# Weight-block loads split into two half-block DMAs, each with its own arrival semaphore and release condition

A Trainium2 kernel in raw Bass, reviewed for correctness before it was run.

## The reference

~~~python
import jax, jax.numpy as jnp
from jax import lax
import numpy as np
D_MODEL = 1024
BATCH = 1
SEQ = 256
DEPTH = 2
DEC_BATCH = 8
DEC_SEQ = 4
PAST_LEN = 2048
PAGE_SIZE = 128
N_MEM = 256
D_CONV = D_MODEL // 2
CONV_K = 3
LRU_WIDTH = D_MODEL // 2
LRU_BLOCKS = 8
LRU_BLOCK = LRU_WIDTH // LRU_BLOCKS
LRU_CONV_K = 4
LRU_C = 8.0
ATT_HEADS = 4
ATT_HEAD_DIM = 128
ATT_WIDTH = ATT_HEADS * ATT_HEAD_DIM
N_BRANCH = 3
D_FF = 2816
IN_SPLITS = [D_CONV, D_CONV, D_CONV, LRU_WIDTH, LRU_WIDTH, ATT_WIDTH, N_BRANCH * D_MODEL]
IN_COLS = sum(IN_SPLITS)
IN_OFFSETS = [int(v) for v in np.cumsum(IN_SPLITS)[:-1]]
DN_ALPHA = (2.0 * DEPTH) ** 0.25
DN_BETA = (8.0 * DEPTH) ** -0.25
LN_EPS = 1e-5
kernel_name = "hybrid_conv_rglru_memattn_decoder_step"
def _layernorm(x, g, b):
    xf = x.astype(jnp.float32)
    mu = jnp.mean(xf, axis=-1, keepdims=True)
    var = jnp.mean(jnp.square(xf - mu), axis=-1, keepdims=True)
    y = (xf - mu) * lax.rsqrt(var + LN_EPS) * g.astype(jnp.float32) + b.astype(jnp.float32)
    return y.astype(x.dtype)
def _swiglu(x, wg, wu, wd):
    return (jax.nn.silu(x @ wg) * (x @ wu)) @ wd
def _causal_dwconv(u, buf, w):
    k = w.shape[0]
    t = u.shape[1]
    ext = jnp.concatenate([buf.astype(u.dtype), u], axis=1)
    y = ext[:, 0:t] * w[0]
    for j in range(1, k):
        y = y + ext[:, j:j + t] * w[j]
    return y, ext[:, t:]
def _block_diag(x, w):
    xs = x.reshape(x.shape[:-1] + (LRU_BLOCKS, LRU_BLOCK))
    return jnp.einsum('btnk,nkj->btnj', xs, w).reshape(x.shape)
def _lin_combine(c1, c2):
    a1, b1 = c1
    a2, b2 = c2
    return a1 * a2, a2 * b1 + b2
def _rg_lru(xc, h0, wa, ba, wx, bx, lam):
    r = jax.nn.sigmoid((_block_diag(xc, wa) + ba).astype(jnp.float32))
    i = jax.nn.sigmoid((_block_diag(xc, wx) + bx).astype(jnp.float32))
    log_a = -LRU_C * r * jax.nn.softplus(-lam.astype(jnp.float32))
    a = jnp.exp(log_a)
    b = jnp.sqrt(-jnp.expm1(2.0 * log_a)) * (i * xc.astype(jnp.float32))
    a_cum, b_cum = lax.associative_scan(_lin_combine, (a, b), axis=1)
    h = a_cum * h0.astype(jnp.float32)[:, None, :] + b_cum
    return h.astype(xc.dtype), h[:, -1].astype(h0.dtype)
def _mixer(x, k_mem, v_mem, conv_buf, lru_buf, h0, w_in, conv_w, conv_out,
           lru_conv_w, lru_conv_b, lru_wa, lru_ba, lru_wx, lru_bx, lru_lambda,
           lru_out, att_out, w_o):
    bsz, t, _ = x.shape
    z = x @ w_in
    cv, cb, cc, lx, lg, q, gl = jnp.split(z, IN_OFFSETS, axis=-1)
    u, new_conv = _causal_dwconv(cc * cv, conv_buf, conv_w)
    y_conv = (cb * u) @ conv_out
    xc, new_lru_buf = _causal_dwconv(lx, lru_buf, lru_conv_w)
    xc = xc + lru_conv_b
    h, h_last = _rg_lru(xc, h0, lru_wa, lru_ba, lru_wx, lru_bx, lru_lambda)
    y_lru = (h * jax.nn.gelu(lg)) @ lru_out
    qh = q.reshape(bsz, t, ATT_HEADS, ATT_HEAD_DIM)
    s = jnp.einsum('bthd,bmhd->bhtm', qh, k_mem).astype(jnp.float32) * (ATT_HEAD_DIM ** -0.5)
    p = jax.nn.softmax(s, axis=-1).astype(x.dtype)
    o = jnp.einsum('bhtm,bmhd->bthd', p, v_mem).reshape(bsz, t, ATT_WIDTH)
    y_att = o @ att_out
    g = jax.nn.sigmoid(gl).reshape(bsz, t, N_BRANCH, D_MODEL)
    merged = g[:, :, 0] * y_conv + g[:, :, 1] * y_lru + g[:, :, 2] * y_att
    return merged @ w_o, new_conv, new_lru_buf, h_last
def _layer(x, k_mem, v_mem, conv_buf, lru_buf, h0, W):
    (ln1_g, ln1_b, ln2_g, ln2_b, ln3_g, ln3_b,
     ffn1_wg, ffn1_wu, ffn1_wd, ffn2_wg, ffn2_wu, ffn2_wd,
     w_in, conv_w, conv_out, lru_conv_w, lru_conv_b, lru_wa, lru_ba, lru_wx, lru_bx,
     lru_lambda, lru_out, att_out, w_o) = W
    x = _layernorm(DN_ALPHA * x + 0.5 * _swiglu(x, ffn1_wg, ffn1_wu, ffn1_wd), ln1_g, ln1_b)
    m, new_conv, new_lru_buf, h_last = _mixer(
        x, k_mem, v_mem, conv_buf, lru_buf, h0, w_in, conv_w, conv_out,
        lru_conv_w, lru_conv_b, lru_wa, lru_ba, lru_wx, lru_bx, lru_lambda,
        lru_out, att_out, w_o)
    x = _layernorm(DN_ALPHA * x + m, ln2_g, ln2_b)
    x = _layernorm(DN_ALPHA * x + 0.5 * _swiglu(x, ffn2_wg, ffn2_wu, ffn2_wd), ln3_g, ln3_b)
    return x, new_conv, new_lru_buf, h_last
def setup_inputs(seed: int = 0) -> dict:
    key = jax.random.key(seed)
    ks = jax.random.split(key, 40)
    f32 = jnp.float32
    nrm = lambda k, shape, s: jax.random.normal(k, shape, f32) * s
    d = DEPTH
    u = jax.random.uniform(ks[0], (d, LRU_WIDTH), f32, 0.9, 0.999)
    a0 = u ** (1.0 / LRU_C)
    lru_lambda = jnp.log(a0) - jnp.log1p(-a0)
    return {
        "x_prompt": nrm(ks[1], (BATCH, SEQ, D_MODEL), 1.0),
        "x_sample": nrm(ks[2], (DEC_BATCH, DEC_SEQ, D_MODEL), 1.0),
        "cache_mem_k": nrm(ks[3], (d, DEC_BATCH, N_MEM, ATT_HEADS, ATT_HEAD_DIM), 1.0),
        "cache_mem_v": nrm(ks[4], (d, DEC_BATCH, N_MEM, ATT_HEADS, ATT_HEAD_DIM), DN_BETA),
        "state_conv": nrm(ks[5], (d, DEC_BATCH, CONV_K - 1, D_CONV), 1.0),
        "state_lru_conv": nrm(ks[6], (d, DEC_BATCH, LRU_CONV_K - 1, LRU_WIDTH), 1.0),
        "state_lru_h": nrm(ks[7], (d, DEC_BATCH, LRU_WIDTH), 0.5),
        "mem_prompt": nrm(ks[8], (BATCH, N_MEM, D_MODEL), 1.0),
        "ln1_g": 1.0 + nrm(ks[9], (d, D_MODEL), 0.02),
        "ln1_b": nrm(ks[10], (d, D_MODEL), 0.02),
        "ln2_g": 1.0 + nrm(ks[11], (d, D_MODEL), 0.02),
        "ln2_b": nrm(ks[12], (d, D_MODEL), 0.02),
        "ln3_g": 1.0 + nrm(ks[13], (d, D_MODEL), 0.02),
        "ln3_b": nrm(ks[14], (d, D_MODEL), 0.02),
        "ffn1_wg": nrm(ks[15], (d, D_MODEL, D_FF), D_MODEL ** -0.5),
        "ffn1_wu": nrm(ks[16], (d, D_MODEL, D_FF), D_MODEL ** -0.5),
        "ffn1_wd": nrm(ks[17], (d, D_FF, D_MODEL), DN_BETA * D_FF ** -0.5),
        "ffn2_wg": nrm(ks[18], (d, D_MODEL, D_FF), D_MODEL ** -0.5),
        "ffn2_wu": nrm(ks[19], (d, D_MODEL, D_FF), D_MODEL ** -0.5),
        "ffn2_wd": nrm(ks[20], (d, D_FF, D_MODEL), DN_BETA * D_FF ** -0.5),
        "w_in": nrm(ks[21], (d, D_MODEL, IN_COLS), D_MODEL ** -0.5),
        "conv_w": nrm(ks[22], (d, CONV_K, D_CONV), CONV_K ** -0.5),
        "conv_out": nrm(ks[23], (d, D_CONV, D_MODEL), DN_BETA * D_CONV ** -0.5),
        "lru_conv_w": nrm(ks[24], (d, LRU_CONV_K, LRU_WIDTH), LRU_CONV_K ** -0.5),
        "lru_conv_b": nrm(ks[25], (d, LRU_WIDTH), 0.02),
        "lru_wa": nrm(ks[26], (d, LRU_BLOCKS, LRU_BLOCK, LRU_BLOCK), LRU_BLOCK ** -0.5),
        "lru_ba": nrm(ks[27], (d, LRU_WIDTH), 0.02),
        "lru_wx": nrm(ks[28], (d, LRU_BLOCKS, LRU_BLOCK, LRU_BLOCK), LRU_BLOCK ** -0.5),
        "lru_bx": nrm(ks[29], (d, LRU_WIDTH), 0.02),
        "lru_lambda": lru_lambda,
        "lru_out": nrm(ks[30], (d, LRU_WIDTH, D_MODEL), DN_BETA * LRU_WIDTH ** -0.5),
        "w_k_mem": nrm(ks[31], (d, D_MODEL, ATT_WIDTH), D_MODEL ** -0.5),
        "w_v_mem": nrm(ks[32], (d, D_MODEL, ATT_WIDTH), DN_BETA * D_MODEL ** -0.5),
        "att_out": nrm(ks[33], (d, ATT_WIDTH, D_MODEL), DN_BETA * ATT_WIDTH ** -0.5),
        "w_o": nrm(ks[34], (d, D_MODEL, D_MODEL), DN_BETA * D_MODEL ** -0.5),
    }
def reference(x_prompt, x_sample, cache_mem_k, cache_mem_v, state_conv, state_lru_conv,
              state_lru_h, mem_prompt, ln1_g, ln1_b, ln2_g, ln2_b, ln3_g, ln3_b,
              ffn1_wg, ffn1_wu, ffn1_wd, ffn2_wg, ffn2_wu, ffn2_wd, w_in, conv_w,
              conv_out, lru_conv_w, lru_conv_b, lru_wa, lru_ba, lru_wx, lru_bx,
              lru_lambda, lru_out, w_k_mem, w_v_mem, att_out, w_o):
    dt = x_prompt.dtype
    bp = x_prompt.shape[0]
    weights = (ln1_g, ln1_b, ln2_g, ln2_b, ln3_g, ln3_b,
               ffn1_wg, ffn1_wu, ffn1_wd, ffn2_wg, ffn2_wu, ffn2_wd,
               w_in, conv_w, conv_out, lru_conv_w, lru_conv_b, lru_wa, lru_ba, lru_wx, lru_bx,
               lru_lambda, lru_out, att_out, w_o)
    xp = x_prompt
    xs = x_sample
    p_k, p_v, p_conv, p_lconv, p_h = [], [], [], [], []
    s_conv, s_lconv, s_h = [], [], []
    for l in range(DEPTH):
        W = tuple(w[l] for w in weights)
        k_mem = (mem_prompt @ w_k_mem[l]).reshape(bp, N_MEM, ATT_HEADS, ATT_HEAD_DIM)
        v_mem = (mem_prompt @ w_v_mem[l]).reshape(bp, N_MEM, ATT_HEADS, ATT_HEAD_DIM)
        conv0 = jnp.zeros((bp, CONV_K - 1, D_CONV), dt)
        lconv0 = jnp.zeros((bp, LRU_CONV_K - 1, LRU_WIDTH), dt)
        h0 = jnp.zeros((bp, LRU_WIDTH), dt)
        xp, nc, nl, nh = _layer(xp, k_mem, v_mem, conv0, lconv0, h0, W)
        p_k.append(k_mem)
        p_v.append(v_mem)
        p_conv.append(nc)
        p_lconv.append(nl)
        p_h.append(nh)
        xs, sc, sl, sh = _layer(xs, cache_mem_k[l], cache_mem_v[l], state_conv[l],
                                state_lru_conv[l], state_lru_h[l], W)
        s_conv.append(sc)
        s_lconv.append(sl)
        s_h.append(sh)
    return (xp, xs,
            jnp.stack(p_k), jnp.stack(p_v), jnp.stack(p_conv), jnp.stack(p_lconv), jnp.stack(p_h),
            jnp.stack(s_conv), jnp.stack(s_lconv), jnp.stack(s_h))
_drawn_inputs = setup_inputs
def setup_inputs(seed=0):
    import zlib
    import numpy as np
    out = dict(_drawn_inputs(seed))
    spreads = {}
    factors = {'cache_mem_k': 8.0, 'cache_mem_v': 8.0, 'lru_ba': 8.0, 'lru_bx': 7.072, 'att_out': 3.443}
    for name, (base, spread) in spreads.items():
        noise = np.random.default_rng([zlib.crc32(name.encode()), seed]).standard_normal(out[name].shape)
        drawn = base * np.exp(spread * noise) if base else spread * noise
        out[name] = __import__('jax').numpy.asarray(drawn.astype(out[name].dtype))
    for name, factor in factors.items():
        out[name] = (out[name] * factor).astype(out[name].dtype)
    return out
~~~

## The kernel before

This version passed the check below.

Parts that the change does not touch are left out, as marked.

~~~python
from contextlib import ExitStack
import concourse.bass as bass
from concourse import mybir
F32 = mybir.dt.float32
F32R = mybir.dt.float32r
ALU = mybir.AluOpType
ACT = mybir.ActivationFunctionType
AX_X = mybir.AxisListType.X
P = 128
HEAD = 128
BC = 256
GELU_C = 0.7978845608028654
GELU_A = 0.044715
ATANH_TERMS = 9
PITCH, SHIFT = 352, 24
WARM_NARROW, WARM_WIDE = 8, 8
ENDS_ON_ACT = 5
ROW_NAMES = ("ln1_g", "ln1_b", "ln2_g", "ln2_b", "ln3_g", "ln3_b", "conv_w", "lru_conv_w", "lru_conv_b",
             "lru_ba", "lru_bx", "lru_lambda")
FILLS = (((("k", 0, 0), ("k", 0, 1), ("v", 0, 0), ("v", 0, 1)), (("k", 1, 0),), (("k", 1, 1),)),
         ((("v", 1, 0), ("v", 1, 1)), (), ()))
def halves(K):
    cut = 4 if K > 4 else 2
    return ((0, cut), (cut, K))
class Plan:
    def __init__(self, L, KF, KB):
# ... lines 27 to 29 left out
        for l in range(L):
            at = {}
            gaps = {"F1": before, "Z": FILLS[l][0], "F2": FILLS[l][1]}
            for name, sizes in (("F1", [8] * KF), ("D1", down * 4), ("Z", [8] * 12), ("B", [8, KB] * 12),
                                ("O", [8] * 4), ("F2", [8] * KF), ("D2", down * 4)):
                fills = gaps.get(name, ())
                if name in gaps and (l, name) != (0, "F1"):
                    self.fills.append([(len(self.size) + 1 + 2 * i, f) for i, f in enumerate(fills)])
                at[name] = len(self.size) + len(fills)
                self.size += [8] * len(fills) + list(sizes)
# ... lines 40 to 42 left out
        self.fills.append([])
        for k, (n, (kind, l, _)) in enumerate(fill for gap in self.fills for fill in gap):
            self.done[l, kind] = k + 1
            self.index[n] = k
    def fills_done(self, l, kind):
        return self.done[l, kind]
    def old_half(self, n, h):
        cut = halves(self.size[n - 2])[0][1]
        return int(halves(self.size[n])[h][1] > cut)
class Order:
    def __init__(self, eng, sem):
# ... lines 54 to 62 left out
def hybrid_decoder_step(nc, I, O, dims):
    L, NS, TS, TP, M, D, FF, CK, LK, AH = dims
    T = TP + NS * TS
    DC = LW = D // 2
    KD = D // P
    KB = DC // P
    KF = FF // P
    NT = TP // P
    MT = M // P
    assert LW == DC == AH * HEAD and TP == M == BC and KF % 2 == 0 and KD == 8 and KB == 4 and L == len(FILLS)
    ALPHA = (2.0 * L) ** 0.25
    EPS = 1e-5
    SCALE = HEAD ** -0.5
    CG, LG_ = CK - 1 + TS, LK - 1 + TS
    CX, LX = CK - 1 + TP + NS * CG, LK - 1 + TP + NS * LG_
    CO, LO = CX - (CK - 1), LX - (LK - 1)
    CS, LS = TP + CK - 1, TP + LK - 1
    DK = (8, 8, KF - 16)
    PAIRS_F, PAIRS_D = KF // 2, KD // 2
    plan = Plan(L, KF, KB)
    NB = len(plan.size)
    ROWS, r = {}, 0
    for name, n in zip(ROW_NAMES, (KD,) * 6 + (CK * KB, LK * KB, KB, KB, KB, KB)):
        ROWS[name] = r
        r += n
    NPR = r
    NSC, NSL = NS * (CK - 1), NS * (LK - 1)
    NST = NSC + NSL + NS
    C_PC, C_PL, C_PH = 0, CK - 1, CK - 1 + LK - 1
    C_SC = C_PH + 1
    C_SL = C_SC + NSC
    C_SH = C_SL + NSL
    NCOL = C_SH + NS
    with ExitStack() as ctx:
        def sb(name, shape, dt=F32):
            return ctx.enter_context(nc.sbuf_tensor(name, shape, dt))
        def sem(name):
            return ctx.enter_context(nc.semaphore(name))
        raw = sb("raw", [P, 2, 8, BC])
        whi = sb("whi", [P, 2, 8, T], F32R)[:, :, :, 0:BC]
        wlo = sb("wlo", [P, 2, 8, T], F32R)[:, :, :, 0:BC]
# ... lines 104 to 124 left out
        KV, BATCH = AH * M, NS // 2
        kv_more = sb("kv_more", [P, 2, KV])
        POOL_WORDS = 2 * KB * LX + 2 * KB * T + KB * T * 2 + KB * CX + 2 * KB * LX
# ... lines 128 to 134 left out
            if len(dims) == 2:
                v = v.rearrange("p (a b) -> p a b", a=dims[0])
            elif len(dims) == 3:
                v = v.rearrange("p (a b c) -> p a b c", a=dims[0], b=dims[1])
            return v
        o = 0
        lxe = view(o, KB, LX); o += KB * LX
        o_xc = o
        xc = view(o, KB, LX); o += KB * LX
        lgb = view(o, KB, T); o += KB * T
        q = view(o, KB, T); o += KB * T
        o_cv = o
        cv = view(o, KB, T); o += KB * T
        cb = view(o, KB, T); o += KB * T
        cve = view(o, KB, CX); o += KB * CX
        o_t2 = o
        t2 = view(o, KB, LX); o += KB * LX
        t3 = view(o, KB, LX); o += KB * LX
        tg = view(o_xc, 2, T)
        t1 = lxe
        u = y[:, :, :].rearrange("p k t -> p (k t)")[:, 0:KB * CX].rearrange("p (k t) -> p k t", k=KB)
        kv = [kv_more[:, e, :] for e in range(2)] + [view(o_cv + e * KV, KV) for e in range(2)]
        assert BATCH == 4 and 2 * KV <= 2 * KB * T + KB * CX and KV == MT * AH * HEAD
        kv_k = [t.rearrange("p (h m) -> p h m", h=AH) for t in kv]
        kv_v = [t.rearrange("p (t c) -> p t c", t=MT) for t in kv]
        a = o_t2
        pr = view(a, NT, M); a += NT * M
        prt = view(a, MT, TP); a += MT * TP
        spr = view(a, M); a += M
        sov = view(a, P); a += P
        assert a <= o_t2 + 2 * KB * LX
        GROUP = NS * TS
        SPREAD = NS * AH * GROUP
        assert GROUP == 32 and 2 * KV + SPREAD <= 2 * KB * T + KB * CX and SPREAD <= KB * LX and SPREAD <= KB * T
        qz_flat = view(o_cv + 2 * KV, SPREAD)
        pz_flat = [view(0, SPREAD), view(2 * KB * LX, SPREAD)]
        qz = qz_flat.rearrange("p (b h c) -> p b h c", b=NS, h=AH)
        pz = [t.rearrange("p (b h c) -> p b h c", b=NS, h=AH) for t in pz_flat]
        a = 0
        th = view(a, 2, T); a += 2 * T
        sg = view(a, 2, T); a += 2 * T
        hf = view(a, 2, T); a += 2 * T
        sums = view(a, 2, 2, T); a += 4 * T
        sq = view(a, 2, T); a += 2 * T
        mean = view(a, T); a += T
        msq = view(a, T); a += T
        var = view(a, T); a += T
        lnv = view(a, T); a += T
        rstd = view(a, T); a += T
        mem = view(a, KD, M); a += KD * M
        raw_first = view(a, 2, T + 2); a += 2 * (T + 2)
        memh, meml = hh[:, 0:KD, 0:M], hl[:, 0:KD, 0:M]
        ps = ctx.enter_context(nc.psum_tensor("ps", [P, 8, 512], F32))
        raw_full = [sem("raw_full0"), sem("raw_full1")]
        first_in = [sem("first_in0"), sem("first_in1"), sem("first_in2")]
        second_in = sem("second_in")
        first_hi, first_lo = sem("first_hi"), sem("first_lo")
        warm_ready = sem("warm_ready")
        hi_ready, lo_ready, pe_half, drained = sem("hi_ready"), sem("lo_ready"), sem("pe_half"), sem("drained")
        x_in = [sem("x_in0"), sem("x_in1"), sem("x_in2"), sem("x_in3")]
        mem_in, pts_in, sts_in, bd_in = sem("mem_in"), sem("pts_in"), sem("sts_in"), sem("bd_in")
        consts, bd_zero = sem("consts"), sem("bd_zero")
        mem_hi, mem_lo = sem("mem_hi"), sem("mem_lo")
        x_full, xh_ready, x_ready = sem("x_full"), sem("xh_ready"), sem("x_ready")
        k_out, v_out, col_out, y_out = sem("k_out"), sem("v_out"), sem("col_out"), sem("y_out")
        der_exp, der_abs = sem("der_exp"), sem("der_abs")
        ffn_tanh, ffn_hi, h_ready = sem("ffn_tanh"), sem("ffn_hi"), sem("h_ready")
        summed, sq_ready, stats_psum = sem("summed"), sem("sq_ready"), sem("stats_psum")
        mean_ready, msq_ready, var_ready, rstd_ready = sem("mean_ready"), sem("msq_ready"), sem("var_ready"), sem("rstd_ready")
        centred, normed, y_last = sem("centred"), sem("normed"), sem("y_last")
        fill_out = sem("fill_out")
        gy_hi, gy_ready, scaled_first, first_ready = (
            sem("gy_hi"), sem("gy_ready"), sem("scaled_first"), sem("first_ready"))
        tile_done, y_tail = sem("tile_done"), sem("y_tail")
        dve_order = sem("dve_order")
        a_full, a_hi, conv_done = sem("a_full"), sem("a_hi"), sem("conv_done")
        xc_ready, bd_psum, bd_tanh = sem("xc_ready"), sem("bd_psum"), sem("bd_tanh")
        g_sq, g_in, g_tanh, lru_t, lru_sqrt, lru_d = sem("g_sq"), sem("g_in"), sem("g_tanh"), sem("lru_t"), sem("lru_sqrt"), sem("lru_d")
        b_full, b_hi, b_ready = sem("b_full"), sem("b_hi"), sem("b_ready")
        gate_tanh, added, m_hi, m_ready = sem("gate_tanh"), sem("added"), sem("m_hi"), sem("m_ready")
        col_ready = sem("col_ready")
        kv_in = [sem("kv_in0"), sem("kv_in1"), sem("kv_in2"), sem("kv_in3")]
        kv_used = sem("kv_used")
        qz_zero, qz_ready, s_negmax, s_exp, s_prob, spt_psum, pz_zero, pz_ready, sov_ready, so_psum = (
            sem("qz_zero"), sem("qz_ready"), sem("s_negmax"), sem("s_exp"), sem("s_prob"), sem("spt_psum"),
            sem("pz_zero"), sem("pz_ready"), sem("sov_ready"), sem("so_psum"))
        sc_psum, p_negmax, p_exp, p_prob, prt_psum, prt_ready = (
            sem("sc_psum"), sem("p_negmax"), sem("p_exp"), sem("p_prob"), sem("prt_psum"), sem("prt_ready"))
        pv_psum, c_hi, c_ready = sem("pv_psum"), sem("c_hi"), sem("c_ready")
        block = ctx.enter_context(nc.Block())
        def samples(v, start, width, lo, hi):
            return v[:, :, start:start + NS * width].rearrange("p k (b w) -> p k b w", w=width)[:, :, :, lo:hi]
        def own_columns(v):
            step = AH * GROUP + TS
            return bass.AP(v.tensor, v.offset, [v.ap[0], [step, NS], [GROUP, AH], [1, TS]])
        def tokens(v):
            return v[:, :, TP:T].rearrange("p k (b w) -> p k b w", w=TS)
        def fill_source(f):
            kind, l, c = f
            return I["w_k_mem" if kind == "k" else "w_v_mem"][l, c]
        def gap(q):
            return plan.fills[q]
        def gains(l, ln):
            r = ROWS[f"ln{ln + 1}_g"]
            return pts[:, l, r:r + 2 * KD].rearrange("p (c k) -> p k c", c=2)
        splits = [q for q in range(3 * L) if gap(q)]
        def third(n, q):
            return n + (4 if gap(q) else 3)
        def z_number(l, j):
            fills = len(gap(3 * l))
            return plan.at[l]["Z"] - fills + j + min(j, fills)
        def z_blocks(l):
            fills = gap(3 * l)
            for j in range(12):
                yield z_number(l, j), j, None
                if j < len(fills):
                    yield fills[j][0], None, fills[j][1]
        @block.sync
        def _(sp):
            def load(n, s, src):
                sp.wait_ge(lo_ready, 2 * n - 2)
                sp.dma_start(raw[:, s, 0:src.shape[1], :], src).then_inc(raw_full[s], 16)
            def fills(gap):
                for n, f in gap:
                    load(n, n % 2, fill_source(f))
            for l in range(L):
                at = plan.at[l]
                def ffn(k, f0, d0, gap):
                    if l == 0 and k == 1:
                        src = I["ffn1_wg"][0, 0]
                        for c, full in enumerate((*first_in, raw_full[0])):
                            sp.dma_start(raw[:, 0, 2 * c:2 * c + 2, :], src[:, 2 * c:2 * c + 2, :]).then_inc(full, 16)
                        src = I["ffn1_wu"][0, 0]
                        for (k0, k1), full in zip(halves(KD), (second_in, raw_full[1])):
                            sp.dma_start(raw[:, 1, k0:k1, :], src[:, k0:k1, :]).then_inc(full, 16)
                    else:
                        n = f0 - len(gap)
                        load(n, n % 2, I[f"ffn{k}_wg"][l, 0])
                        fills(gap)
                        load(f0 + 1, (f0 + 1) % 2, I[f"ffn{k}_wu"][l, 0])
                    with sp.Fori(1, PAIRS_F) as i:
                        for s, w in enumerate((f"ffn{k}_wg", f"ffn{k}_wu")):
                            load(f0 + 2 * i + s, (f0 + s) % 2,
                                 I[w][l, bass.ds(i, 1)].rearrange("o p k n -> p (o k) n"))
                    for b in range(3 * PAIRS_D):
                        j, c = divmod(b, 3)
                        load(d0 + b, (d0 + b) % 2, I[f"ffn{k}_wd"][l, j][:, 8 * c:8 * c + DK[c], :])
                ffn(1, at["F1"], at["D1"], gap(3 * l - 1) if l else ())
                for n, j, f in z_blocks(l):
                    load(n, n % 2, I["w_in"][l, j] if f is None else fill_source(f))
                for b, w in enumerate(("conv_out", "lru_out", "att_out")):
                    for i in range(PAIRS_D):
                        n = at["B"] + 8 * b + 2 * i
                        load(n, n % 2, I["w_in"][l, 12 + 4 * b + i])
                        load(n + 1, (n + 1) % 2, I[w][l, i])
                for j in range(PAIRS_D):
                    load(at["O"] + j, (at["O"] + j) % 2, I["w_o"][l, j])
                ffn(2, at["F2"], at["D2"], gap(3 * l + 1))
            for p in range(PAIRS_D - 1):
                sp.wait_ge(x_full, KD * (3 * L - 1) + min(2 * p + 2, ENDS_ON_ACT))
                if 2 * p + 2 > ENDS_ON_ACT:
                    sp.wait_ge(y_last, 2 * p + 2 - ENDS_ON_ACT)
                sp.dma_start(O["y"][:, 2 * p:2 * p + 2, :], x[:, 2 * p:2 * p + 2, :]).then_inc(y_out, 16)
            sp.wait_ge(k_out, 16 * L)
            sp.wait_ge(v_out, 16 * L)
            sp.wait_ge(col_out, 16 * L)
            sp.wait_ge(y_out, 16 * PAIRS_D)
        @block.gpsimd
        def _(pool_e):
            g = nc.gpsimd
            g.memset(ident[:, :], 0.0).then_inc(consts, 1)
            pool_e.wait_ge(consts, 1)
            g.affine_select(out=ident[:, :], in_=ident[:, :], compare_op=ALU.not_equal, fill=1.0, base=0,
                            pattern=[[-1, P]], channel_multiplier=1).then_inc(consts, 1)
            g.memset(ones[:, :], 1.0 / D).then_inc(consts, 1)
            for i, c in enumerate((4.0, 2.0, 4.0)):
                g.memset(eps[:, i:i + 1], EPS * c * c).then_inc(consts, 1)
            g.memset(junk[:, :], 1.0).then_inc(consts, 1)
            g.memset(bd[:, :, :, :], 0.0).then_inc(bd_zero, 1)
            pool_e.wait_ge(bd_zero, 1)
            pool_e.wait_ge(x_ready, KD)
            g.dma_start(pts[:, :, :], I["params"]).then_inc(pts_in, 16)
            pool_e.wait_ge(h_ready, 3)
            g.dma_start(sts[:, :, :, :], I["states"]).then_inc(sts_in, 16)
            g.dma_start(mem[:, :, :], I["mem"]).then_inc(mem_in, 16)
            for l in range(L):
                if l > 0:
                    pool_e.wait_ge(bd_psum, l * 8)
                for j, w in enumerate(("lru_wa", "lru_wx")):
                    for e in range(2):
                        h = P // 2
                        g.dma_start(bd[e * h:(e + 1) * h, j, :, e * h:(e + 1) * h],
                                    I[w][l].rearrange("(k e) a b -> e a k b", e=2)[e]).then_inc(bd_in, 16)
                pool_e.wait_ge(fill_out, plan.fills_done(l, "k"))
                g.dma_start(O["p_mem_k"][l], kt[:, :, :]).then_inc(k_out, 16)
                pool_e.wait_ge(fill_out, plan.fills_done(l, "v"))
                g.dma_start(O["p_mem_v"][l], vt[:, :, :]).then_inc(v_out, 16)
                for b in range(2 * NS):
# ... lines 333 to 350 left out
        def _(pe):
# ... lines 352 to 360 left out
            def stream(n, s, K, operand, bank, start=True, stop=True, ready=None):
                for h, (k0, k1) in enumerate(halves(K)):
                    pe.wait_ge(lo_ready, 2 * n + h + 1)
                    for k in range(k0, k1):
                        if ready is not None:
                            ready(k)
# ... lines 367 to 372 left out
            def first_blocks(n):
                for s, k in ((s, k) for s in range(2) for k in range(KD)):
# ... lines 375 to 378 left out
                    if s == 0 and k % 2 == 0:
                        pe.wait_ge(lo_ready if k % 4 else first_lo, k // 4 + 1)
                    for h, (k0, _) in enumerate(halves(KD)):
                        if s == 1 and k == k0:
                            pe.wait_ge(lo_ready, 2 * (n + s) + h + 1)
                    for t in range(2):
                        out = ps[:, 2 * s + t, 0:T]
# ... lines 386 to 395 left out
            def early_block(n, q, blocks, behind_first):
                s = n % 2
                pe.wait_ge(drained, n - blocks)
                for h, (k0, k1) in enumerate(halves(KD)):
                    pe.wait_ge(lo_ready, 2 * n + h + 1)
                    for k in range(k0, k1):
                        pe.wait_ge(gy_ready, (KD + 1) * q + k + 2)
                        for t in range(2):
# ... lines 404 to 415 left out
            def fill(n, f):
                s, bank = n % 2, 6
                pe.wait_ge(fill_out, plan.index[n])
                for h, (k0, k1) in enumerate(halves(KD)):
                    pe.wait_ge(lo_ready, 2 * n + h + 1)
                    for k in range(k0, k1):
                        for t in range(2):
                            out, c = ps[:, bank + t, 0:BC], slice(t * P, (t + 1) * P)
# ... lines 424 to 430 left out
            def last_block(n, K, operand, bank, start, l, ln, blocks):
                q, s, fills = 3 * l + ln, n % 2, gap(3 * l + ln)
                def stat(kind, tile, first=False, last=False):
                    return mm(ps[:, 4 + kind, 0:T], ones[:, :], tile, start=first, stop=last)
                cut = halves(K)[0][1]
                for t in range(2):
                    for k in range(K):
                        if t == 0 and k in (0, cut):
                            pe.wait_ge(lo_ready, 2 * n + (k > 0) + 1)
                        if t == 1 and k == K - 1:
                            for kind in range(2):
# ... lines 442 to 463 left out
            for l in range(L):
                at = plan.at[l]
                def ffn(f, f0, d0, ln):
                    def pair(i):
                        for s in range(2):
                            n = f0 + 2 * i + s
                            pe.wait_ge(drained, n - 1)
                            stream(n, (f0 + s) % 2, KD, x_tiles, 2 * s)
                    if l + f == 0:
                        first_blocks(f0)
                    else:
                        first_of_x(f0 + 1, 3 * l + 2 * f - 1)
                    with pe.Fori(0, PAIRS_F // 2) as i:
                        pair(2 * i + 1)
# ... lines 478 to 489 left out
                def lru_gates(r):
                    pe.wait_ge(xc_ready, l * KB + 2 * r + 2)
                    pe.wait_ge(bd_in, (l + 1) * 64)
                    pe.wait_ge(fill_out, plan.fills_done(0, "v") if l == 0 else plan.fills_done(1, "v"))
                    if r:
                        pe.wait_ge(bd_tanh, l * 8 + 4)
# ... lines 496 to 499 left out
                Z, B = at["Z"], at["B"]
# ... lines 501 to 565 left out
                        prompt_scores(0)
                    if i == 0:
                        pe.wait_ge(conv_done, l + 1)
                    project(0, i)
                for i in range(PAIRS_D):
                    if i > 0:
                        pe.wait_ge(p_exp, l * (NT * AH) + NT * i)
                        prompt_scores(i)
                    gate(1, i)
                    if i == 0:
                        pe.wait_ge(s_prob, l + 1)
                        for m in range(MT):
                            r = nc.tensor.transpose(ps[:, 7, m * P:(m + 1) * P], spr[:, m * P:(m + 1) * P], ident[:, :])
                        r.then_inc(spt_psum, 1)
                    prompt_transposes(i)
                    if i == 0:
                        pe.wait_ge(b_ready, l + 1)
                    project(1, i)
                    if i == 0:
                        pe.wait_ge(pz_ready, MT * (l + 1))
                    prompt_values(i)
                    if i % 2:
                        for b in range(BATCH):
                            sample_values(i // 2 * BATCH + b)
                def sample_outputs(k):
                    if k == KD // 2:
                        pe.wait_ge(sov_ready, l + 1)
                        nc.tensor.transpose(ps[:, 6, HEAD:HEAD + P], sov[:, :], ident[:, :]).then_inc(so_psum, 1)
                for i in range(PAIRS_D):
                    gate(2, i, sample_outputs if i == 0 else None)
                    if i == 0:
                        pe.wait_ge(c_ready, (l + 1) * (AH + 1))
                    project(2, i)
                pe.wait_ge(gate_tanh, (l + 1) * (3 * PAIRS_D))
                for j in range(PAIRS_D):
                    n = at["O"] + j
                    if j > 0:
                        pe.wait_ge(drained, n - 1)
                    if j == 0:
                        stream(n, n % 2, KD, h_tiles(3 * KB), 0,
                               ready=lambda k: pe.wait_ge(m_ready, l * PAIRS_D + k // 2 + 1) if k % 2 == 0 else None)
                    elif j < PAIRS_D - 1:
                        stream(n, n % 2, KD, h_tiles(3 * KB), 2 * (j % 2))
                    else:
                        last_block(n, KD, h_tiles(3 * KB), 2 * (j % 2), True, l, 1, 1)
                ffn(1, at["F2"], at["D2"], 2)
        @block.scalar
        def _(act):
            s_ = nc.scalar
            def split(n, s, k0, k1):
                s_.copy(whi[:, s, k0:k1, :], raw[:, s, k0:k1, :]).then_inc(hi_ready, 1)
            def hi(n, h):
                k0, k1 = halves(plan.size[n])[h]
                if h == 0:
                    act.wait_ge(raw_full[n % 2], 16 * (n // 2 + 1))
                act.wait_ge(pe_half, 2 * (n - 2) + 1 + plan.old_half(n, h))
                split(n, n % 2, k0, k1)
            for c in range(PAIRS_D):
                s_.dma_start(x[:, 2 * c:2 * c + 2, :], I["x"][:, 2 * c:2 * c + 2, :]).then_inc(x_in[c], 16)
            for c in range(PAIRS_D):
                p = slice(2 * c, 2 * c + 2)
                act.wait_ge((*first_in, raw_full[0])[c], 16)
                s_.copy(whi[:, 0, p, :], raw[:, 0, p, :]).then_inc(hi_ready if c % 2 else first_hi, 1)
                act.wait_ge(x_in[c], 16)
                s_.copy(xh[:, p, :], x[:, p, :]).then_inc(xh_ready, 2)
            for (k0, k1), full in zip(halves(KD), (second_in, raw_full[1])):
                act.wait_ge(full, 16)
                split(1, 1, k0, k1)
            def load_ln():
                s_.activation(junk[:, 1:2], junk[:, 0:1], ACT.Ln)
            act.wait_ge(consts, 7)
            for l in range(L):
                at = plan.at[l]
                def ffn(f, f0, d0, ln):
                    q, s = 3 * l + ln, f0 % 2
                    def pair(i, first_of_stage):
                        n = f0 + 2 * i
                        def hi_next(e, h):
                            k0, k1 = halves(KD)[h]
                            if h == 0:
                                act.wait_ge(raw_full[(s + e) % 2], 16 * ((f0 + 2 + e) // 2 + 1) + 16 * i)
                            act.wait_ge(pe_half, 2 * (n + e) + 1 + h)
                            split(n + 2 + e, (s + e) % 2, k0, k1)
                        def gate_tanh_():
                            s_.activation(th[:, :, :], ps[:, 0:2, 0:T], ACT.Tanh, scale=0.5).then_inc(ffn_tanh, 1)
                        if first_of_stage:
                            act.wait_ge(first_ready, 2 * (q - ln + (0 if f == 0 else 2)))
                            s_.activation(th[:, :, :], sg[:, :, :], ACT.Tanh, scale=0.5).then_inc(ffn_tanh, 1)
                            hi_next(1, 0)
                            hi_next(1, 1)
                            write_x(*divmod(3 * l + 2 * f - 1, 3), 0)
                        else:
                            hi_next(0, 0)
                            act.wait_ge(pe_half, 2 * n + 2)
                            gate_tanh_()
                            hi_next(0, 1)
                            hi_next(1, 0)
                            hi_next(1, 1)
                        act.wait_ge(drained, n + 2)
                        s_.copy(hh[:, bass.ds(i * 2, 2), :], hf[:, :, :]).then_inc(ffn_hi, 1)
                        if first_of_stage:
                            write_x(*divmod(3 * l + 2 * f - 1, 3), 1)
                    start = 0
                    if l + f > 0:
                        pair(0, True)
                        start = 1
                    with act.Fori(start, PAIRS_F) as i:
                        pair(i, False)
                    load_ln()
                    for b in range(3 * PAIRS_D - 1):
                        j, c = divmod(b, 3)
                        n = d0 + b
                        if b == 3 * PAIRS_D - 2 and q in splits:
                            memory_hi(q, 2 * (n - 1) + 2)
                        for h in range(2):
                            if n + 2 < NB:
                                hi(n + 2, h)
                        if c == 2:
                            squares(n, j, l, ln)
                    norm(n + 1, l, ln)
                def memory_hi(q, used):
                    act.wait_ge(mem_in, 16 if q == 0 else 32)
                    act.wait_ge(pe_half, used)
                    for h in range(2):
                        c = slice(4 * h, 4 * h + 4)
                        s_.copy(memh[:, c, :], mem[:, c, :]).then_inc(mem_hi, 1)
                def squares(n, j, l, ln):
                    q = 3 * l + ln
                    act.wait_ge(drained, n + 1)
                    out = sums[:, 1] if j == 0 else sq[:, :, :]
                    s_.activation(out, y[:, 2 * j:2 * j + 2, :], ACT.Square).then_inc(sq_ready, 1)
                    if q < 3 * L - 1:
                        if j == 0:
                            s_.copy(xh_wide[:, :, T:T + 2], gains(l, ln)).then_inc(gy_hi, 1)
# ... lines 700 to 776 left out
                Z, B = at["Z"], at["B"]
# ... lines 778 to 796 left out
                def lru_tanh(r):
                    for k in range(2):
                        for j, t in enumerate((t1, t2)):
                            act.wait_ge(bd_psum, l * 8 + 4 * r + 2 * k + j + 1)
                            s_.activation(t[:, 2 * r + k, 0:LO], ps[:, 4 + 2 * k + j, 0:LO], ACT.Tanh, scale=0.5,
# ... lines 802 to 876 left out
        def _(dve):
            v = nc.vector
            sub, add, mult = ALU.subtract, ALU.add, ALU.mult
            od = Order(dve, dve_order)
            def rest(out, full, high):
                return v.tensor_tensor(out, full, high.bitcast(F32), sub)
            def split(n, s, h, k0, k1):
                dve.wait_ge(hi_ready, 2 * n + h + 1)
                rest(wlo[:, s, k0:k1, :], raw[:, s, k0:k1, :], whi[:, s, k0:k1, :]).then_inc(lo_ready, 1)
            def lo(n, h):
                k0, k1 = halves(plan.size[n])[h]
                split(n, n % 2, h, k0, k1)
            dve.wait_ge(bd_zero, 1)
            v.tensor_copy(hh[:, KF - 1, 0:BC], bd[:, 0, 0:2, :].rearrange("p k c -> p (k c)")).then_inc(warm_ready, 1)
            for c in range(PAIRS_D):
                p = slice(2 * c, 2 * c + 2)
                dve.wait_ge(hi_ready if c % 2 else first_hi, c // 2 + 1)
                rest(wlo[:, 0, p, :], raw[:, 0, p, :], whi[:, 0, p, :]).then_inc(lo_ready if c % 2 else first_lo, 1)
                dve.wait_ge(x_in[c], 16)
                dve.wait_ge(xh_ready, 2 * c + 2)
# ... lines 897 to 899 left out
            for l in range(L):
                at = plan.at[l]
                def gate_constants():
                    dve.wait_ge(pts_in, 16)
                    for j, name in enumerate(("lru_ba", "lru_bx")):
                        od.did(v.tensor_scalar(der[:, j, :], pts[:, l, ROWS[name]:ROWS[name] + KB], 0.5, None, mult))
                    dve.wait_ge(der_exp, l + 1)
# ... lines 907 to 923 left out
                    lam = ROWS["lru_lambda"]
                    od.did(v.tensor_scalar(der[:, 3, :], pts[:, l, lam:lam + KB], -2.0, 0.0, mult, ALU.max))
                    od.last()
                    od.did(v.scalar_tensor_tensor(der[:, 2, :], acc, 4.0, der[:, 3, :], mult, add))
                def ffn(f, f0, d0, ln):
                    q, s = 3 * l + ln, f0 % 2
                    done = l * (2 * PAIRS_F) + f * PAIRS_F
                    def pair(i, first_of_stage):
                        n = f0 + 2 * i
                        def lo_next(e, h):
                            split(n + 2 + e, (s + e) % 2, h, *halves(KD)[h])
                        if first_of_stage:
                            lo_next(0, 1)
# ... lines 937 to 950 left out
                        dve.wait_ge(ffn_hi, done + i + 1)
                        rest(hl[:, bass.ds(i * 2, 2), :], hf[:, :, :], hh[:, bass.ds(i * 2, 2), :]).then_inc(h_ready, 1)
                    start = 0
                    if l + f > 0:
# ... lines 955 to 1017 left out
                def norm(n, scale, blocks, l, ln):
# ... lines 1019 to 1021 left out
                    v.scalar_tensor_tensor(y[:, KD - 2, :], x[:, KD - 2, :], scale, ps[:, bank, 0:T],
                                           mult, add).then_inc(y_tail, 1)
                    for kind, tile in enumerate((y[:, KD - 2, :], sq[:, 0, :])):
                        if kind == 0:
                            dve.wait_ge(y_tail, q + 1)
# ... lines 1027 to 1046 left out
                    dve.wait_ge(var_ready, 2 * q + 1)
                    v.tensor_scalar(var[:, :], var[:, :], 0.0, None, ALU.max).then_inc(var_ready, 1)
                    dve.wait_ge(mean_ready, q + 1)
                    for p in range(PAIRS_D):
# ... lines 1051 to 1098 left out
                Z, B, O_ = at["Z"], at["B"], at["O"]
# ... lines 1100 to 1212 left out
                def prompt_max(i):
                    dve.wait_ge(sc_psum, l * AH + i + 1)
                    od.did(v.tensor_reduce(sm[:, 0:2], ps[:, 4, 0:NT * M].rearrange("p (t m) -> p t m", t=NT), AX_X, ALU.max))
                    od.last()
                    v.tensor_scalar(sm[:, 2:4], sm[:, 0:2], -SCALE, None, mult).then_inc(p_negmax, 1)
# ... lines 1218 to 1318 left out
def kernel(**inputs):
# ... lines 1320 to 1324 left out
    L, D, FF = a["ffn1_wg"].shape
    _, TP, _ = a["x_prompt"].shape
    NS, TS, _ = a["x_sample"].shape
    M = a["mem_prompt"].shape[1]
    CK, DC = a["conv_w"].shape[1:]
    LK = a["lru_conv_w"].shape[1]
    AH, HD = a["cache_mem_k"].shape[3:]
    KD, KB, T = D // P, DC // P, TP + NS * TS
    def cut(w, first, cols):
        w = w[:, :, first:first + cols]
        return w.reshape(L, w.shape[1] // P, P, cols // BC, BC).transpose(0, 3, 2, 1, 4)
    arrays = {}
    for name in ("ffn1_wg", "ffn1_wu", "ffn1_wd", "ffn2_wg", "ffn2_wu", "ffn2_wd", "w_in", "conv_out", "lru_out",
                 "att_out", "w_o", "w_k_mem", "w_v_mem"):
        arrays[name] = cut(a[name], 0, a[name].shape[2])
    x = _np.concatenate([a["x_prompt"][0], a["x_sample"].reshape(NS * TS, D)], axis=0)
    arrays["x"] = x.T.reshape(KD, P, T).transpose(1, 0, 2)
# ... lines 1342 to 1351 left out
    NSC, NSL = NS * (CK - 1), NS * (LK - 1)
# ... lines 1353 to 1356 left out
    for name, value in arrays.items():
        value = _np.ascontiguousarray(value)
        feeds[f"in_{name}"] = value
        I[name] = nc.dram_tensor(f"in_{name}", value.shape, _mybir.dt.from_np(value.dtype), kind="ExternalInput").ap()
    for name, shape in outs.items():
        O[name] = nc.dram_tensor(f"out_{name}", shape, _mybir.dt.float32, kind="ExternalOutput").ap()
# ... lines 1363 to 1368 left out
    edges = _np.cumsum((0,) + sizes)
    pc, pl, ph, sc, sl, sh = (cols[:, e0:e1] for e0, e1 in zip(edges, edges[1:]))
    result = (y[:TP].reshape(1, TP, D), y[TP:].reshape(NS, TS, D), k, v,
              pc.reshape(L, 1, CK - 1, DC), pl.reshape(L, 1, LK - 1, DC), ph.reshape(L, 1, DC),
# ... lines 1373 to 1375 left out
~~~

## The change

From block 2 on, each weight block used to arrive in `raw` by one DMA, issued only after the whole block two places earlier had been split into its high and low parts. The load is now cut along `halves(K)`, so the first half of a block can be fetched as soon as the rows it covers are free. ScalarE can likewise start on a half as soon as that half has landed. Arrival is counted in four semaphores `raw_full[s][h]`, and the specially loaded blocks 0 and 1 feed only the second-half counters.

~~~diff
--- before.py
+++ after.py
@@ -184,9 +184,9 @@
         mem = view(a, KD, M); a += KD * M
         raw_first = view(a, 2, T + 2); a += 2 * (T + 2)
         memh, meml = hh[:, 0:KD, 0:M], hl[:, 0:KD, 0:M]
         ps = ctx.enter_context(nc.psum_tensor("ps", [P, 8, 512], F32))
-        raw_full = [sem("raw_full0"), sem("raw_full1")]
+        raw_full = [[sem(f"raw_full{s}{h}") for h in range(2)] for s in range(2)]
         first_in = [sem("first_in0"), sem("first_in1"), sem("first_in2")]
         second_in = sem("second_in")
         first_hi, first_lo = sem("first_hi"), sem("first_lo")
         warm_ready = sem("warm_ready")
@@ -250,33 +250,38 @@
                 if j < len(fills):
                     yield fills[j][0], None, fills[j][1]
         @block.sync
         def _(sp):
+            def load_half(n, s, h, src, old):
+                k0, k1 = halves(src.shape[1])[h]
+                sp.wait_ge(lo_ready, 2 * (n - 2) + 1 + old)
+                sp.dma_start(raw[:, s, k0:k1, :], src[:, k0:k1, :]).then_inc(raw_full[s][h], 16)
             def load(n, s, src):
-                sp.wait_ge(lo_ready, 2 * n - 2)
-                sp.dma_start(raw[:, s, 0:src.shape[1], :], src).then_inc(raw_full[s], 16)
+                for h in range(2):
+                    load_half(n, s, h, src, max(h, plan.old_half(n, h)))
             def fills(gap):
                 for n, f in gap:
                     load(n, n % 2, fill_source(f))
             for l in range(L):
                 at = plan.at[l]
                 def ffn(k, f0, d0, gap):
                     if l == 0 and k == 1:
                         src = I["ffn1_wg"][0, 0]
-                        for c, full in enumerate((*first_in, raw_full[0])):
+                        for c, full in enumerate((*first_in, raw_full[0][1])):
                             sp.dma_start(raw[:, 0, 2 * c:2 * c + 2, :], src[:, 2 * c:2 * c + 2, :]).then_inc(full, 16)
                         src = I["ffn1_wu"][0, 0]
-                        for (k0, k1), full in zip(halves(KD), (second_in, raw_full[1])):
+                        for (k0, k1), full in zip(halves(KD), (second_in, raw_full[1][1])):
                             sp.dma_start(raw[:, 1, k0:k1, :], src[:, k0:k1, :]).then_inc(full, 16)
                     else:
                         n = f0 - len(gap)
                         load(n, n % 2, I[f"ffn{k}_wg"][l, 0])
                         fills(gap)
                         load(f0 + 1, (f0 + 1) % 2, I[f"ffn{k}_wu"][l, 0])
                     with sp.Fori(1, PAIRS_F) as i:
                         for s, w in enumerate((f"ffn{k}_wg", f"ffn{k}_wu")):
-                            load(f0 + 2 * i + s, (f0 + s) % 2,
-                                 I[w][l, bass.ds(i, 1)].rearrange("o p k n -> p (o k) n"))
+                            src = I[w][l, bass.ds(i, 1)].rearrange("o p k n -> p (o k) n")
+                            for h in range(2):
+                                load_half(f0 + 2 * i + s, (f0 + s) % 2, h, src, h)
                     for b in range(3 * PAIRS_D):
                         j, c = divmod(b, 3)
                         load(d0 + b, (d0 + b) % 2, I[f"ffn{k}_wd"][l, j][:, 8 * c:8 * c + DK[c], :])
                 ffn(1, at["F1"], at["D1"], gap(3 * l - 1) if l else ())
@@ -615,21 +620,20 @@
             def split(n, s, k0, k1):
                 s_.copy(whi[:, s, k0:k1, :], raw[:, s, k0:k1, :]).then_inc(hi_ready, 1)
             def hi(n, h):
                 k0, k1 = halves(plan.size[n])[h]
-                if h == 0:
-                    act.wait_ge(raw_full[n % 2], 16 * (n // 2 + 1))
+                act.wait_ge(raw_full[n % 2][h], 16 * (n // 2 + h))
                 act.wait_ge(pe_half, 2 * (n - 2) + 1 + plan.old_half(n, h))
                 split(n, n % 2, k0, k1)
             for c in range(PAIRS_D):
                 s_.dma_start(x[:, 2 * c:2 * c + 2, :], I["x"][:, 2 * c:2 * c + 2, :]).then_inc(x_in[c], 16)
             for c in range(PAIRS_D):
                 p = slice(2 * c, 2 * c + 2)
-                act.wait_ge((*first_in, raw_full[0])[c], 16)
+                act.wait_ge((*first_in, raw_full[0][1])[c], 16)
                 s_.copy(whi[:, 0, p, :], raw[:, 0, p, :]).then_inc(hi_ready if c % 2 else first_hi, 1)
                 act.wait_ge(x_in[c], 16)
                 s_.copy(xh[:, p, :], x[:, p, :]).then_inc(xh_ready, 2)
-            for (k0, k1), full in zip(halves(KD), (second_in, raw_full[1])):
+            for (k0, k1), full in zip(halves(KD), (second_in, raw_full[1][1])):
                 act.wait_ge(full, 16)
                 split(1, 1, k0, k1)
             def load_ln():
                 s_.activation(junk[:, 1:2], junk[:, 0:1], ACT.Ln)
@@ -641,10 +645,9 @@
                     def pair(i, first_of_stage):
                         n = f0 + 2 * i
                         def hi_next(e, h):
                             k0, k1 = halves(KD)[h]
-                            if h == 0:
-                                act.wait_ge(raw_full[(s + e) % 2], 16 * ((f0 + 2 + e) // 2 + 1) + 16 * i)
+                            act.wait_ge(raw_full[(s + e) % 2][h], 16 * ((f0 + 2 + e) // 2 + h) + 16 * i)
                             act.wait_ge(pe_half, 2 * (n + e) + 1 + h)
                             split(n + 2 + e, (s + e) % 2, k0, k1)
                         def gate_tanh_():
                             s_.activation(th[:, :, :], ps[:, 0:2, 0:T], ACT.Tanh, scale=0.5).then_inc(ffn_tanh, 1)
~~~

## The check

The check is the build for the chip, then a run in the instruction-level simulator with its race detector on. The run must end, and the outputs must be finite and agree with the reference within bounds. The ways it can end:

A. it passes
B. a data race: two accesses to the same memory (SBUF, PSUM or DRAM) that nothing orders, a PSUM bank conflict among them
C. a semaphore race: a wait that different increments can meet, or an increment or clear that is not ordered with a wait and can change what the wait sees
D. deadlock or hang: instructions wait on each other for ever, whether the build finds the cycle, the simulator stops, or the run times out
E. NaN or inf turns up in an output or on the way
F. wrong values: finite, but they differ from the reference by more than the check allows
G. a read of memory that was never written or still holds another tile's data, or an access out of bounds
H. the build refuses the kernel: no space, an operand or instruction that the hardware rules do not allow, or a check of the builder such as low-precision accumulation
I. the chip stops the program with an error

## The review, before the run

**Buffer reuse in `raw`.** The writers are sync DMAs. The readers are the ScalarE copy into `whi` and the VectorE subtract into `wlo`. VectorE waits `hi_ready >= 2n+h+1` before the subtract, so `lo_ready` covers both readers. `lo_ready` rises by two per block, in block order, so `2(n-2)+1` means the first half of block n-2 is consumed and `2(n-2)+2` means all of it is. The new wait is `2 * (n - 2) + 1 + old`, with `old = max(h, plan.old_half(n, h))`.

Checked for these pairs of sizes, where 8 and 6 cut at 4, and 4 cuts at 2:
- 8 after 8, or 6 and 8 in either order: half 0 is rows 0:4, the old first half is also 0:4, and `old` is 0. Half 1 waits for the whole block. Safe.
- 8 after 4 (`O`+1 after the last `KB` block): half 0 is 0:4 and the old cut is 2, so `old_half` gives 1 and both old halves are awaited. Safe.
- 4 after 8 (first `KB` block after Z): half 0 is 0:2, inside the old 0:4. Half 1 is 2:4 and waits for everything. Safe.
- Rows left from block n-4 were released earlier still.

The dynamic loop passes `old = h` directly. Every block there and two before it (gate, up or fill) has size 8, so this agrees with `old_half`.

**Start-up.** Block 0 raises `lo_ready` only for c = 1 and c = 3; c = 0 and c = 2 raise `first_lo`. Block 2 half 0 waits `lo_ready >= 1`, which is c = 1 (rows 2:4). Rows 0:2 were read by the earlier VectorE instruction c = 0. This relies on VectorE finishing in order, as the old wait for 2 already did for c = 0 and c = 2. Block 2 half 1 waits for 2, and block 3 half 0 waits for 3.

**Arrival counts.** Block 0 adds 16 to `raw_full[0][1]` only, and block 1 adds 16 to `raw_full[1][1]` only; their first halves use `first_in` and `second_in`. After block n, half 1 therefore stands at `16(n//2+1)` and half 0 at `16(n//2)`. The wait `16 * (n // 2 + h)` is exact for both. Block 2 gives 16 and 32.

In `hi_next` the block is f0+2+e+2i, so `16 * ((f0 + 2 + e) // 2 + h) + 16 * i` is the same number. The slot `(s + e) % 2` has the same parity as the block. The last trip reaches the first two down blocks, which `load` issues as two halves.

**Two DMAs on one semaphore.** Half h of block n+2 cannot start until `lo_ready` shows half h of block n consumed, which follows ScalarE's wait on that same counter. No wait can be met by a later DMA's increments. This respects the Trainium skill's "DMA: Bandwidth & Descriptors", which warns that overlapping DMAs on one semaphore mislead a wait.

**Deadlock.** Sync's half-0 wait is never stronger than the old one, and the half-1 wait equals the old `2n-2`. ScalarE waits for half 0 earlier than before. Its new half-1 wait depends only on a DMA that the old half-0 wait also needed. No new cycle appears.

**Indices, build and numerics.** `src.shape[1]` matches `plan.size[n]` at the visible calls: 8 for gates, fills, `w_in` and `w_o`; `KB` for output projections; `DK[c]` for down. `load`, which reads `plan.size[n - 2]`, is never called for n < 2. Two more semaphores should fit. The arithmetic is unchanged, and each element is copied once to the same place.

**Least trusted place.** The `Fori` on sync slices a dynamically offset, rearranged source (`src[:, k0:k1, :]`) and now carries four register-valued waits and four dynamic DMAs. The slice only adds a constant to the offset. The waits are affine in `i` and not negative at i = 1, where block 2 needs 1. The omitted ScalarE lines must reach `raw` through `hi`; the visible ones go through `hi` or `hi_next`, apart from the start-up splits, which wait for each arrival themselves.

Chances: A 90%, B 3%, C 1%, D 2%, E 0.5%, F 1%, G 0.5%, H 1.5%, I 0.5%.

Forecast: A

## The result

The version passed the check. It also gave the right result on a Trainium2 chip.

## An earlier try

An earlier version of this change failed with a semaphore race:

~~~text
SemaphoreRace: SP (I-218) increments semaphore 103:raw_full11 from 400 to 416 and is not ordered after Activation (I-9416)'s wait for it >= 400, which can be met by SP (I-210) (incremented it to 400) and also by this update: on hardware the wait may pass after either.
~~~

From that version to this one:

~~~diff
--- before.py
+++ after.py
@@ -251,19 +251,19 @@
                     yield fills[j][0], None, fills[j][1]
         @block.sync
         def _(sp):
             def load_half(n, s, h, src, old):
                 k0, k1 = halves(src.shape[1])[h]
                 sp.wait_ge(lo_ready, 2 * (n - 2) + 1 + old)
                 sp.dma_start(raw[:, s, k0:k1, :], src[:, k0:k1, :]).then_inc(raw_full[s][h], 16)
             def load(n, s, src):
                 for h in range(2):
-                    load_half(n, s, h, src, plan.old_half(n, h))
+                    load_half(n, s, h, src, max(h, plan.old_half(n, h)))
             def fills(gap):
                 for n, f in gap:
                     load(n, n % 2, fill_source(f))
             for l in range(L):
                 at = plan.at[l]
                 def ffn(k, f0, d0, gap):
                     if l == 0 and k == 1:
                         src = I["ffn1_wg"][0, 0]
                         for c, full in enumerate((*first_in, raw_full[0][1])):
~~~

## Why

**Arrival counters: the place an earlier try decides.** ScalarE waits `act.wait_ge(raw_full[n % 2][h], 16 * (n // 2 + h))`. Here what satisfies the race detector is that the DMA for block n+2, half h, is issued after this wait has passed. Sync now guarantees it by `load_half(n, s, h, src, max(h, plan.old_half(n, h)))`, feeding `sp.wait_ge(lo_ready, 2 * (n - 2) + 1 + old)`. From block 2 on, half 1 therefore always waits for `2 * (n - 2) + 2`, the second half of block n-2 consumed. VectorE raises that count only after `hi_ready`, which ScalarE raises only after its own wait.

The earlier try passed `plan.old_half(n, h)` alone. That function says whether the new half's rows pass the old block's cut. It answers a question about memory, and the semaphore needs a different one.

The numbers locate the failure. Half 1 of an odd block leaves its counter at `16 * (n // 2 + 1)`, so 400 is block 49 and 416 is block 51. Layer 0 has 22 F1 blocks, 12 down blocks and 4 + 12 Z blocks, numbers 0 to 49, so B begins at 50 and block 51 has size `KB` = 4. This count takes the omitted `before` as empty and `down` as three sizes. Blocks 0 and 1 starting the stream and the `DK` triple support that.

For block 51 half 1, `halves(4)[1]` is (2, 4), and block 49's cut is 4. `4 > 4` is false, so `old_half` is 0 and sync waited for `lo_ready` 99 where 100 was needed. Rows 2:4 were indeed free. But ScalarE could still be waiting for 400 on block 49's rows 4:8 while block 51 added to the same counter. The Trainium skill's page "DMA: Bandwidth & Descriptors" says that a DMA's 16 increments come from engines that finish independently, so two DMAs in flight can fill one count together. With `max`, the wait is 100 and the race is gone.

Half 0 never needed the `max`. Its wait is at least `2 * (n - 2) + 1`, which already follows ScalarE's wait on the half-0 counter.

**Rows of `raw`.** `old_half` is still needed for half 0. An 8-row block after a 4-row block writes rows 0:4 over an old cut of 2, so `old_half` gives 1 and the whole old block is awaited. Passing plain `h` in `load` would let that DMA overwrite rows 2:4 while they may still be read; not run. In the `Fori`, plain `h` suffices, since these blocks and those two before them have size 8.

**The offset between halves.** Of the four `raw_full` counters, blocks 0 and 1 feed only `raw_full[0][1]` and `raw_full[1][1]`, so half 0 lags by 16, and `n // 2 + h` matches. Using `n // 2 + 1` for both halves would make ScalarE wait at block 2 half 0 for 32 with only 16 there. The next 16 come from sync's later load of block 4, which waits for `lo_ready` 5, raised only after that ScalarE wait: a deadlock; not run.

**What is not settled.** The runs show no timing, so any gain is unproved. Omitted lines of the engines were not read. No run isolates the start-up case, where block 2 half 0 relies on VectorE finishing its c = 0 subtract before its c = 1 subtract raises `lo_ready`.

## On a chip

This version also gave the right result on a Trainium2 chip. One correct chip run is weak evidence about races in general: by the skill page "DMA: Bandwidth & Descriptors", a DMA's increments arrive from engines that finish independently, so a shared count may go wrong only in some timings. The argument for safety on chip rests on the `lo_ready` waits in the code.

## The review in hindsight

The forecast was right. The step that decided it is "Half h of block n+2 cannot start until `lo_ready` shows half h of block n consumed, which follows ScalarE's wait on that same counter." This is exactly the property whose absence made the earlier try fail.

One weakness is real. In the list of sizes, "4 after 8 (first `KB` block after Z)" is treated only as a question of rows: "Half 1 is 2:4 and waits for everything. Safe." The review does not say that rows alone would allow a weaker wait there, since `old_half` returns 0, and that `max(h, ...)` is kept for the semaphore's sake. That case, in which the counter asks for a stronger wait than memory does, deserved to be named as the least trusted place ahead of the sliced source in the `Fori`.

## What to carry to other kernels

When one load is split into several DMAs with their own arrival semaphores, check two orders for each part: that the bytes it overwrites are free, and, where the earlier DMA on that part's semaphore may still be in flight, that the consumer's last wait on that semaphore has already passed. The first does not imply the second, least of all when block sizes change and the new part fits inside bytes released early. Walk every pair of consecutive sizes in a slot, and compute both the wait the rows need and the wait the counter needs.
